# A change to a kernel

A Trainium2 kernel in Tile. Each change is traced through the code before it is run; then its result is given, and at the end why.

## The inputs

From the reference program:

~~~python
D_MODEL = 1024
BATCH = 1
SEQ = 1024
DEPTH = 1
HEAD_DIM = 64
N_FOX_HEADS = 8
N_SB_HEADS = 8
FOX_WIDTH = N_FOX_HEADS * HEAD_DIM
SB_WIDTH = N_SB_HEADS * HEAD_DIM
MIX_WIDTH = FOX_WIDTH + SB_WIDTH
IN_COLS = 3 * FOX_WIDTH + 3 * SB_WIDTH + N_FOX_HEADS
Q_BLOCK = 128
N_MEM = 256
N_MEM_HEADS = 4
MEM_HEAD_DIM = D_MODEL // N_MEM_HEADS
D_FF = ((8 * D_MODEL // 3 + 255) // 256) * 256
CONV_WIDTH = 3
EPS = 1e-6
kernel_name = "hybrid_fox_stickbreak_memxattn_convffn"
_drawn_inputs = setup_inputs
def setup_inputs(seed: int = 0) -> dict:
    key = jax.random.key(seed)
    ks = jax.random.split(key, 24)
    f32 = jnp.float32
    def nrm(k, shape, fan_in):
        return jax.random.normal(k, shape, f32) * (fan_in ** -0.5)
    def gain(k, shape):
        return 1.0 + 0.02 * jax.random.normal(k, shape, f32)
    return {
        "x": jax.random.normal(ks[0], (BATCH, SEQ, D_MODEL), f32),
        "mem": jax.random.normal(ks[1], (BATCH, N_MEM, D_MODEL), f32),
        "attn_norm_g": gain(ks[2], (DEPTH, D_MODEL)),
        "w_in": nrm(ks[3], (DEPTH, D_MODEL, IN_COLS), D_MODEL),
        "b_forget": jnp.linspace(1.0, 6.0, N_FOX_HEADS, dtype=f32)[None, :]
                    + 0.1 * jax.random.normal(ks[4], (DEPTH, N_FOX_HEADS), f32),
        "fox_out_g": gain(ks[5], (DEPTH, FOX_WIDTH)),
        "sb_out_g": gain(ks[6], (DEPTH, SB_WIDTH)),
        "w_out": nrm(ks[7], (DEPTH, MIX_WIDTH, D_MODEL), MIX_WIDTH),
        "xattn_norm_g": gain(ks[8], (DEPTH, D_MODEL)),
        "mem_norm_g": gain(ks[9], (DEPTH, D_MODEL)),
        "w_mq": nrm(ks[10], (DEPTH, D_MODEL, D_MODEL), D_MODEL),
        "w_mkv": nrm(ks[11], (DEPTH, D_MODEL, 2 * D_MODEL), D_MODEL),
        "w_mo": nrm(ks[12], (DEPTH, D_MODEL, D_MODEL), D_MODEL),
        "ffn_norm_g": gain(ks[13], (DEPTH, D_MODEL)),
        "w_up": nrm(ks[14], (DEPTH, D_MODEL, 2 * D_FF), D_MODEL),
        "conv_w": nrm(ks[15], (DEPTH, CONV_WIDTH, 2 * D_FF), CONV_WIDTH),
        "conv_b": 0.02 * jax.random.normal(ks[16], (DEPTH, 2 * D_FF), f32),
        "w_down": nrm(ks[17], (DEPTH, D_FF, D_MODEL), D_FF),
        "final_norm_g": gain(ks[18], (D_MODEL,)),
    }
def setup_inputs(seed=0):
    import zlib
    import numpy as np
    out = dict(_drawn_inputs(seed))
    spreads = {}
    factors = {'attn_norm_g': 2.669,
     'fox_out_g': 5.226,
     'sb_out_g': 5.088,
     'xattn_norm_g': 8.0,
     'mem_norm_g': 8.0,
     'ffn_norm_g': 4.772,
     'conv_b': 4.984,
     'final_norm_g': 2.903}
    for name, (base, spread) in spreads.items():
        noise = np.random.default_rng([zlib.crc32(name.encode()), seed]).standard_normal(out[name].shape)
        drawn = base * np.exp(spread * noise) if base else spread * noise
        out[name] = __import__('jax').numpy.asarray(drawn.astype(out[name].dtype))
    for name, factor in factors.items():
        out[name] = (out[name] * factor).astype(out[name].dtype)
    return out
~~~

## The kernel

This version passes the check below. Parts that the changes do not touch are left out, as marked.

~~~python
from bisect import insort
from contextlib import ExitStack
from heapq import heappop, heappush
import concourse.bass as bass
import concourse.tile as tile
from concourse import mybir
from concourse._compat import with_exitstack
from concourse.masks import make_identity
F32 = mybir.dt.float32
F32R = mybir.dt.float32r
BF16 = mybir.dt.bfloat16
AF = mybir.ActivationFunctionType
# ... lines 13 to 16 left out
P = 128
D = 1024
KC = D // P
S = 1024
TB = S // P
# ... lines 22 to 36 left out
class Step:
    def __init__(self, eng, length, f, after, take, give, at, late, lock, behind, seq):
        self.eng, self.length, self.f, self.after = eng, length, f, after
        self.take, self.give, self.at, self.late, self.lock, self.behind, self.seq = take, give, at, late, lock, behind, seq
        self.begin = self.end = None
class Plan:
    def __init__(self, bufs, ahead=None):
        self.bufs, self.steps, self.emitted, self.ahead = dict(bufs), [], 0, ahead
    def add(self, eng, length, f, after=(), take=(), give=(), at=0.0, late=200, lock=False,
            behind=None):
        s = Step(eng, length, f, list(after), list(take), list(give), at, late, lock, behind,
                 len(self.steps))
        self.steps.append(s)
        return s
# ... lines 51 to 60 left out
    def run(self):
        left = self.steps[self.emitted:]
        due = {e: [] for e in ("PE", "ACT", "DVE", "POOL", "DMA")}
        free, locked = dict.fromkeys(due, 0.0), dict.fromkeys(due, 0.0)
        followers, missing, order, ending = {}, {}, [], []
        for s in left:
            fore = [p for p in s.after if p.end is None]
# ... lines 68 to 73 left out
        while len(order) < len(left):
# ... lines 75 to 77 left out
            for eng, q in due.items():
                if free[eng] > now:
                    continue
                for n, (_, _, ready, s) in enumerate(q):
                    if ready > now or s.behind is not None and s.behind.begin is None:
# ... lines 83 to 89 left out
                    slow = s.lock and other and locked[other] > now
# ... lines 91 to 93 left out
                    if s.lock:
# ... lines 95 to 98 left out
                    heappush(events, s.end + s.late)
                    for f in followers.get(s.seq, ()):
                        missing[f.seq] -= 1
                        if not missing[f.seq]:
                            insort(due[f.eng], (f.at, f.seq, max(p.end + p.late * (self.ahead is None or p.eng != f.eng) for p in f.after), f))
# ... lines 104 to 114 left out
def hybrid_block(ctx, tc, x, mem, w, wf, pcol, bfg, fing, out):
    nc = tc.nc
    V, A, G, T = nc.vector, nc.scalar, nc.gpsimd, nc.tensor
# ... lines 118 to 147 left out
    def make_w(rp, wp):
        def get(i, eng=G, later=None):
            hi = wp.tile([P, 1024], F32R, tag="whi", name=f"whi{i}")
            lo = wp.tile([P, 1024], F32R, tag="wlo", name=f"wlo{i}")
            for c in (slice(0, 512), slice(512, 1024)):
                raw = rp.tile([P, 512], F32, tag="wraw", name=f"wraw{i}", bufs=3)
                in_turn("load", lambda: nc.sync.dma_start(raw, w[i, :, c]))
                if eng is A:
                    A.activation(hi[:, c], raw, AF.Copy)
                else:
                    in_turn("high", lambda: G.tensor_scalar(out=hi[:, c], in0=raw, scalar1=1.0, scalar2=0.0,
                                                            op0=ALU.mult, op1=ALU.add))
                def low(c=c, raw=raw):
                    in_turn("low", lambda: V.tensor_tensor(lo[:, c], raw, hi[:, c].bitcast(F32), op=ALU.subtract))
                if later is None:
                    low()
                else:
                    later.append(low)
            return hi, lo
# ... lines 167 to 171 left out
    def split(hi, lo, ps, scale):
        if isinstance(scale, float):
            A.activation(hi, ps, AF.Copy, scale=scale)
        else:
            A.activation(hi, ps, AF.Identity, scale=scale)
        V.scalar_tensor_tensor(out=lo, in0=ps, scalar=scale, in1=hi.bitcast(F32),
                               op0=ALU.mult, op1=ALU.subtract)
    def norm_half(src_tiles, gcol, hi, lo, pst, wk, n=4, tags=(("T", 2),), xtag="xn", eng=V, then=()):
# ... lines 180 to 190 left out
                G.tensor_scalar(out=t, in0=xs, scalar1=rs[:, j:j + 1], scalar2=0.0, op0=ALU.mult, op1=ALU.add)
            xn.append(t)
        if then:
            last_w["low"] = i_
        for f in then:
            f()
        for kc in range(KC):
            tg, nb = tags[kc % len(tags)]
            pt = pst.tile([P, 512], F32, tag=tg, name="ptn", bufs=nb)
            for j in range(n):
                T.transpose(pt[:, j * P:(j + 1) * P], xn[j][:, kc * P:(kc + 1) * P], ident)
            split(hi[kc], lo[kc], pt[:, :n * P], col(gcol + kc))
    ti = 0
    wp = ctx.enter_context(tc.tile_pool(name="wp", bufs=2, reuse_waits="tile"))
    getw = make_w(wp, wp)
    slot_pool = {}
    ta = ctx.enter_context(tc.tile_pool(name="ta", bufs=1, reuse_waits="tile"))
    pad = ctx.enter_context(tc.tile_pool(name="pad", bufs=1, side="right"))
    V.memset(pad.tile([P, 56], F32, name="pad"), 0.0)
    tb_ = ctx.enter_context(tc.tile_pool(name="tb", bufs=1, side="right", reuse_waits="tile"))
    sqp = ctx.enter_context(tc.tile_pool(name="sqp", bufs=1, reuse_waits="tile"))
    slot_pool.update({0: ta, 3: ta, 1: tb_, 2: tb_})
    def slot(k, nm, kc=KC, dt=F32R):
        t = slot_pool[k].tile([P, 4096], dt, tag=f"t{k}", name=nm)
# ... lines 215 to 220 stand in the diff
    def half(k, l, nm):
        return slot_list(k, nm + "h"), slot_list(l, nm + "l")
    def eight(nm, n):
        t = [qkp["f"].tile([P, 1024], F32R, tag=g, name=f"{nm}_{g}{i}", bufs=b)
             for g, b, i in (("q", 2, 0), ("q", 2, 1), ("k1", 2, 0), ("k1", 2, 1), ("k20", 1, 0))]
        v5 = vp.tile([P, 2, 1024], F32R, tag="v", name=nm + "_v0")
        v7 = vp.tile([P, 2, 1024], F32R, tag="v", name=nm + "_v1")
        t += [v5[:, 0, :], v5[:, 1, :], v7[:, 0, :]]
        w_ = 4096 // n
        t = [x_[:, c:c + w_] for x_ in t for c in range(0, 1024, w_)]
        return t[:n], t[n:]
    att = ExitStack()
    ps = att.enter_context(tc.tile_pool(name="ps", bufs=2, space=PSUM, reuse_waits="tile"))
    first_w, later = [], []
    hT = [half(0, 1, "h1_0"), half(2, 3, "h1_1")]
    with tc.tile_pool(name="nx", bufs=4, side="right", reuse_waits="tile") as nx:
        for th in range(2):
            xt = []
            for j in range(4):
                t = nx.tile([P, D], F32, tag="xin", name="xin")
                nc.sync.dma_start(t, x[(4 * th + j) * P:(4 * th + j + 1) * P, :])
                xt.append(t)
                if th == 0 and j % 2 == 1:
                    first_w.append(getw(ti, later=later))
# ... lines 245 to 261 left out
    qkp["s"] = att.enter_context(tc.tile_pool(name="qks", bufs=2, reuse_waits="tile"))
    pp = att.enter_context(tc.tile_pool(name="pp", bufs=1, reuse_waits="tile"))
    sw = att.enter_context(tc.tile_pool(name="sw", bufs=2, reuse_waits="tile"))
    def forget():
        wfr = sw.tile([P, 512], F32, tag="ost", name="wfr")[:, :8 * KC].rearrange("p (k c) -> p k c", k=KC)
        wft = sw.tile([P, 512], F32R, tag="ost", name="wft")
        wfh, wfl = [wft[:, i * 8 * KC:(i + 1) * 8 * KC].rearrange("p (k c) -> p k c", k=KC) for i in range(2)]
        nc.scalar.dma_start(wfr, wf)
        A.activation(wfh, wfr, AF.Copy)
        V.tensor_tensor(wfl, wfr, wfh.bitcast(F32), op=ALU.subtract)
        fz = sw.tile([8, S], F32, tag="aw", name="fz")
        fe = sw.tile([8, S], F32, tag="aw", name="fe")
        fc = pp.tile([8, S], F32, tag="p7", name="fc")
        for th in range(2):
            pf = ps.tile([P, 512], F32, tag="P", name="pf")
            for kc in range(KC):
                mm3(pf[:8, :], (wfh[:, kc, :], wfl[:, kc, :]),
                    (hT[th][0][kc], hT[th][1][kc]), kc == 0, kc == KC - 1)
            A.activation(fz[:, th * 512:(th + 1) * 512], pf[:8, :], AF.Identity, bias=bf)
        A.activation(fe, fz, AF.Abs)
        A.activation(fe, fe, AF.Exp, scale=-1.0)
        A.activation(fe, fe, AF.Ln, bias=1.0)
        V.tensor_scalar(out=fz, in0=fz, scalar1=-1.0, scalar2=0.0, op0=ALU.mult, op1=ALU.max)
        V.tensor_tensor_scan(out=fc, data0=fz, data1=fe, initial=0.0, op0=ALU.add, op1=ALU.add)
        nc.sync.dma_start(negc_d, fc)
# ... lines 287 to 293 stand in the diff
    def act(n):
        return 45 + n * 0.93
# ... lines 296 to 301 stand in the diff
            t["raw"] = sw.tile([P, 1024], F32, tag="aw", name=f"wraw{i}")
            nc.sync.dma_start(t["raw"], w[i])
        l_ = plan.add(DMA, 1800, load, [d_ for grp in groups[-4:] for d_ in grp.done], ["aw"], at=at, late=1800)
        out_ = []
        for n in range(2):
            tag, bufs = ("tl", NL) if key[1] + n < 2 else ("ost", 2)
            def high(n=n):
                t["hi"].append(sw.tile([P, 512], F32R, tag="pth", name=f"whi{i}", bufs=NT))
                A.activation(t["hi"][n], t["raw"][:, n * 512:(n + 1) * 512], AF.Copy)
            def low(n=n, tag=tag, bufs=bufs):
                t["lo"].append(sw.tile([P, 512], F32R, tag="ptl" if tag == "tl" else tag, name=f"wlo{i}", bufs=bufs))
                V.tensor_tensor(t["lo"][n], t["raw"][:, n * 512:(n + 1) * 512], t["hi"][n].bitcast(F32), op=ALU.subtract)
            h_ = plan.add(ACT, act(512), high, [l_] + chain[3] + out_[-2:-1], ["th"], at=at)
            out_ += [h_, plan.add(DVE, dve(512), low, [h_], [tag], at=at, lock=True)]
        return out_
# ... lines 317 to 325 stand in the diff
                    t["hi"] = wp.tile([P, 1024], F32R, tag="whi", name=f"whi{i}")
                A.activation(t["hi"][:, c], t["raw", n], AF.Copy)
            def low(n=n, c=c):
                if n == 0:
                    t["lo"] = wp.tile([P, 1024], F32R, tag="wlo", name=f"wlo{i}")
# ... lines 331 to 340 stand in the diff
        return [weights[i][a].rearrange("p (k c) -> p k c", k=k) for a in ("hi", "lo")]
    vdone, qkdone, rowdone = {}, {}, {}
    line = []
    def proj_v(pr, wi, pace, ready=None):
        pvs = {}
        def products(tb, k, kc0):
            if k == 0 and kc0 == 0:
                pvs[tb] = ps.tile([P, 512], F32, tag="P", name="pv")
            th, o = tb // 4, (tb % 4) * P
            wt = parts(wi + k, 4)
            for kc in (4 * k + kc0, 4 * k + kc0 + 1):
                mm3(pvs[tb][:, :256], (hT[th][0][kc][:, o:o + P], hT[th][1][kc][:, o:o + P]),
                    [t[:, kc % 4, :] for t in wt], kc == 0, kc == KC - 1)
        def high(tb):
            if pr not in vts:
                vts[pr] = [vp.tile([P, TB, 2, 2 * HD], F32R, tag="v", name=f"v{pr}{a}") for a in range(2)]
            p4 = pvs[tb][:, :256].rearrange("p (h d) -> p h d", h=4)
            for a in range(2):
                A.activation(vts[pr][a][:, tb, :, :HD], p4[:, 2 * a:2 * a + 2, :], AF.Copy)
        def low(tb):
            p4 = pvs[tb][:, :256].rearrange("p (h d) -> p h d", h=4)
            for a in range(2):
                V.tensor_tensor(vts[pr][a][:, tb, :, HD:], p4[:, 2 * a:2 * a + 2, :],
                                vts[pr][a][:, tb, :, :HD].bitcast(F32), op=ALU.subtract)
        h_ = []
        for tbs in ((0, 1), (2,), (3,), (4,), (5,), (6, 7)):
            for k in range(2):
                for tb in tbs:
                    for kc0 in (0, 2):
                        at = pace(6 * mm(256))
                        last = k == 1 and tb == 7 and kc0 == 2
                        line.append(plan.add(PE, 6 * mm(256), lambda tb=tb, k=k, kc0=kc0: products(tb, k, kc0),
                                             line[-1:] + ready[k], ["P"] * (k == 0 and kc0 == 0),
                                             ["hi", "hi", "lo", "lo"] * last, at=at))
                    if k == 1:
                        x_ = plan.add(ACT, 2 * act(128), lambda tb=tb: high(tb), [line[-1]] + h_,
                                      ["v", "v"] * (tb == 0), at=at - E_LEAD)
                        h_ = [x_]
                        vdone[pr, tb] = plan.add(DVE, 2 * dve(128), lambda tb=tb: low(tb), [x_], [], ["P"], at=at - E_LEAD)
    def proj_qk(kind, pr, wi, pace, ready):
# ... lines 381 to 401 left out
        def low(which, th):
# ... lines 403 to 410 left out
        for which in range(2):
            for th in range(2):
                for kc in range(KC):
                    at = pace(3 * mm(512))
                    line.append(plan.add(PE, 3 * mm(512), lambda which=which, th=th, kc=kc: products(which, th, kc),
                                         line[-1:] + ready[which], ["P"] * (kc == 0),
                                         ["hi", "lo"] * (th == 1 and kc == KC - 1), at=at))
                qkdone[kind, pr, which, th, "read"] = line[-1]
                rows = [rowdone[kind, pr - 1, a, g] for a in range(2) for g in range(2)] if pr else []
                h_ = plan.add(ACT, (2 + 2 * which) * act(512), lambda which=which, th=th: high(which, th), [line[-1]] + rows,
                              at=at - E_LEAD)
                qkdone[kind, pr, which, th] = [plan.add(DVE, 2 * dve(512), lambda which=which, th=th: low(which, th),
                                                        [h_], [], ["P"], at=at - E_LEAD)]
    def proj_mem(wi, pace, ready):
        cell = {}
        def room():
            mk_ = slot(1, "mk")
            mT_ = slot(0, "mT")
            mk.extend([mk_[:, :, a * NMEM:(a + 1) * NMEM] for a in range(2)])
            cell["mT"] = [[mT_[:, kc, a * NMEM:(a + 1) * NMEM] for kc in range(KC)] for a in range(2)]
            nc.sync.dma_start(mT_.rearrange("p k c -> p (k c)").bitcast(F32), mT_d.bitcast(F32))
        moved = plan.add(DMA, 100, room, [qkdone["s", 3, 1, 0, "read"]], at=0, late=8000)
# ... lines 433 to 440 left out
        def vals(nh, kc, mb):
            mT = cell["mT"]
            if kc == 0 and mb == 0:
                if nh == 0:
                    mv_ = slot(2, "mv", 4)
                    mv.extend([mv_[:, 2 * a:2 * a + 2, :] for a in range(2)])
# ... lines 447 to 450 left out
        def hi_lo(o, src, n, at):
            h_ = plan.add(ACT, act(n), lambda: A.activation(o()[0], src(), AF.Copy), [line[-1]], at=at - E_LEAD)
            plan.add(DVE, dve(n), lambda: V.tensor_tensor(o()[1], src(), o()[0].bitcast(F32), op=ALU.subtract),
                     [h_], [], ["P"], at=at - E_LEAD)
        for c in range(KC):
            for kc0 in range(0, KC, 2):
                at = pace(6 * mm(256))
                line.append(plan.add(PE, 6 * mm(256), lambda c=c, kc0=kc0: keys(c, kc0),
                                     line[-1:] + ready[c] + [moved], ["P"] * (kc0 == 0), ["hi", "lo"] * (kc0 == 6),
                                     at=at))
            hi_lo(lambda c=c: (mk[0][:, c, :], mk[1][:, c, :]), lambda c=c: cell["pk", c][:, :NMEM], NMEM, at)
        for nh in range(2):
            for kc in range(KC):
                for mb in range(2):
                    at = pace(3 * mm(512))
                    line.append(plan.add(PE, 3 * mm(512), lambda nh=nh, kc=kc, mb=mb: vals(nh, kc, mb),
                                         line[-1:] + ready[KC + 4 * nh + kc // 2], ["P", "P"] * (kc == 0 and mb == 0),
                                         ["hi", "lo"] * (kc % 2 and mb), at=at))
# ... lines 469 to 472 left out
    negcs, kindend, before, stored, rms = {}, [], [None, None], {}, []
    class Group:
# ... lines 475 to 477 left out
        def scores(self):
            kind, pr, a, g = self.kind, self.pr, self.a, self.g
            self.done = []
            for j in range(4):
# ... lines 482 to 486 left out
                need = qkdone[kind, pr, 0, g] + sum([qkdone[kind, pr, 1, th] for th in range(g + 1)], [])
                ms = []
                for n, (c0, w_) in enumerate(ch):
                    ms.append(plan.add(PE, 2 * mm(w_), lambda i=i, c_=c_, n=n, c0=c0, w_=w_:
                                       self.score(i, c_, n, c0, w_), need + ms,
                                       ["S"] + [f"p{i}", "fx" if kind == "f" else "aw"] * (n == 0), at=at,
                                       behind=before[0]))
                    before[0] = ms[-1]
                self.last_score = ms[-1]
                if kind == "f":
                    prev = [plan.add(POOL, 250, lambda i=i, c_=c_: self.fox0(i, c_), [negcs[2 * pr + a]["in"]], ["nm"],
                                     at=at - R_STEP, lock=True, behind=before[1])]
                    before[1] = prev[0]
                    for n, (c0, w_) in enumerate(ch):
                        last = n == len(ch) - 1
                        prev = [plan.add(DVE, 100 + dve(w_) + 130 * last + 175 * (last and w_ > P),
                                         lambda i=i, c_=c_, n=n, c0=c0, w_=w_: self.fox1(i, c_, n, c0, w_),
                                         prev + [ms[n]], [],
                                         ["S"] + ["nm"] * last + ["negc"] * (i == 7 and last), at=at)]
# ... lines 506 to 508 left out
                    o_ = plan.add(POOL, 100 + n0 * 1.05, lambda i=i, c_=c_: self.fox3(i, c_), [r_], [], ["fx"], at=at, lock=True)
                    last = e_
                else:
# ... lines 512 to 520 left out
                    o_ = plan.add(POOL, 200 + n0 * 2.3, lambda i=i, c_=c_: self.sb4(i, c_), [s_] + pos, [], ["aw"], at=at,
                                  lock=True)
                    last = ng[-1]
                self.done.append(o_)
# ... lines 525 to 577 left out
        def values(self):
            kind, pr, a, g, m = self.kind, self.pr, self.a, self.g, self.m
            nkb = 4 * g + 4
            t_, h_, l_, o_ = chain
            for kb in range(nkb):
# ... lines 583 to 588 left out
                l_ = [plan.add(DVE, dve(n), lambda kb=kb, n=n: self.low(kb, n), h_ + l_, ["tl"], ["T"], at=at)]
                o_ = [plan.add(PE, 2 * mm(n), lambda kb=kb, n=n: self.apply(kb, n), l_ + o_ + [vdone[pr, kb]],
                               ["O"] * (kb == 0), ["th", "tl"] + ["v"] * (kb == 7 and a == 1), at=at)]
            chain[:] = t_, h_, l_, o_
            e_ = plan.add(ACT, act(512), self.end1, o_, ["ost"] * (a == 0), at=at)
# ... lines 594 to 599 left out
            if not keep:
                z_ = plan.add(DMA, 200, self.end5, [y_], at=at, late=2000)
                stored.setdefault(kind, []).append(z_)
                plan.add(DMA, 0, lambda: None, [z_], [], ["th", "tl"], at=at)
            q_ = plan.add(ACT, act(512), self.end6, [y_], [], ["ost"] * (pr == 0), at=at)
            if pr > 0:
                q_ = plan.add(POOL if pr < 3 else DVE, 1280 if pr < 3 else dve(512), self.end7, [q_], [], ["ost"], at=at,
                              lock=True)
# ... lines 608 to 617 left out
            t = self.sp["th", kb] = sw.tile([P, 512], F32R, tag="pth", name="pth", bufs=NT)
            A.activation(t[:, 512 - n:], self.sp["pt", kb][:, 512 - n:], AF.Copy)
        def low(self, kb, n):
# ... lines 621 to 669 left out
    rsg = [const.tile([P, TB], F32, name=f"rsg{s}") for s in range(2)]
# ... lines 671 to 680 left out
        rsqrt_mean(r, r, 4, 512)
    k2s = {k: [qkp[k].tile([P, S], F32R, tag=f"k2{a}", name=f"k2{k}{a}", bufs=1) for a in range(2)] for k in KINDS}
    for k in KINDS:
        for a in range(2):
            (G if k == "f" else V).memset(k2s[k][a][(1 - a) * HD:(2 - a) * HD, :].bitcast(F32), 0.0)
    sqacc = {"f": sw.tile([P, S], F32, name="sqaccf", bufs=1), "s": sqp.tile([P, S], F32, tag="sq", name="sqaccs")}
    vts, qks, osts, mk, mv = {}, {}, {}, [], []
    mixS = room = None
    MIXED = 40
    QK, VAL, TAIL, FOX, LAST = 21.8, 22.5, 1.6, 8.044, (11.147, 13.376)
    share = [QK + VAL] + [7.66, 7.66, 7.66, 7.66, 8.46, 8.46, 8.46, 8.46, 8.06, 8.06, 8.06, 8.06, 8.46, 8.46, 8.46, 8.46, 8.06, 8.06, 8.06, 8.06, 8.46, 8.46, 8.46, 8.46, 10.755, 10.755, 10.755, 10.755, 14.818, 14.818, 14.818, 14.818]
    share.append(1e3)
    spot = [0, 0.0]
    def pace(length):
        while spot[1] >= share[spot[0]] * 1e3:
            spot[1] -= share[spot[0]] * 1e3
            spot[0] += 1
        at = spot[0] - 1 + spot[1] / (share[spot[0]] * 1e3)
        spot[1] += length
        return at
    def mixed_first(wi, pace, ready):
        m, xs, x_, moved = {}, {}, {}, {}
        def room(th, k):
            t = slot(k, f"mxf{th}")
# ... lines 705 to 711 stand in the diff
                                          [r_] + stored["f"][th::2], at=0, late=2600) for a in range(2)]
        def load_x(nh, t2):
            rows = slice(t2 * 2 * P, (t2 + 1) * 2 * P)
            xs[nh, t2] = sw.tile([P, D], F32, tag="negc", name="xs", bufs=2).rearrange("p (b c) -> p b c", b=2)
            nc.sync.dma_start(xs[nh, t2], x[rows, nh * 512:(nh + 1) * 512].rearrange("(b p) c -> p b c", p=P))
        def store_x(nh, t2):
            rows = slice(t2 * 2 * P, (t2 + 1) * 2 * P)
            nc.sync.dma_start(x1_d[rows, nh * 512:(nh + 1) * 512].rearrange("(b p) c -> p b c", p=P), xs[nh, t2])
        def products(key, nh, tb, kc):
            if kc == 0:
                xs["pm", nh, tb] = ps.tile([P, 512], F32, tag="P", name="pm")
            wt = weights[key]
            wt = [wt[a][kc % 2] if isinstance(wt[a], list) else wt[a][:, kc % 2 * 512:(kc % 2 + 1) * 512]
                  for a in ("hi", "lo")]
            c = slice(tb % 4 * P, (tb % 4 + 1) * P)
            mm3(xs["pm", nh, tb], [t[:, kc, c] for t in m[tb // 4]], wt, kc == 0, kc == 3)
        def add_x(nh, tb):
            t = xs[nh, tb // 2][:, tb % 2, :]
            V.scalar_tensor_tensor(out=t, in0=xs["pm", nh, tb], scalar=rsg[0][:, tb:tb + 1], in1=t,
                                   op0=ALU.mult, op1=ALU.add)
        keys = [wi + i for i in range(4)]
        for th, nh in ((0, 0), (0, 1), (1, 1), (1, 0)):
            kept = (th, nh) == (0, 1)
            if (th, nh) == (1, 0):
                at = spot[0] - 1 + spot[1] / (share[spot[0]] * 1e3) - W_LEAD - 1
                keys[:2] = [("late", i) for i in range(2)]
                ready[:2] = [prep_late(wi + i, at, keys[i]) for i in range(2)]
            b0 = 4 * th
            for tbs in ((b0, b0 + 1), (b0 + 2, b0 + 3)):
                for tb in tbs:
                    if tb % 2 == 0:
                        x_[nh, tb // 2] = plan.add(DMA, 900, lambda nh=nh, tb=tb: load_x(nh, tb // 2), [], ["negc"],
                                                   at=spot[0] - 2, late=2600)
                for kc, tb in [(2 * k + i, tb) for k in range(2) for tb in tbs for i in range(2)]:
# ... lines 746 to 748 left out
                    line.append(plan.add(PE, 3 * mm(512), lambda key=key, nh=nh, tb=tb, kc=kc: products(key, nh, tb, kc),
                                         line[-1:] + ready[2 * nh + kc // 2] + moved[th, kc], ["P"] * (kc == 0),
                                         ["hi", "lo"] * last, at=at))
                    if kc < 3:
                        continue
                    e_ = plan.add(DVE, dve(512), lambda nh=nh, tb=tb: add_x(nh, tb), [line[-1], x_[nh, tb // 2]] + rms[th:th + 1],
                                  [], ["P"], at=at - E_LEAD)
                    if tb % 2 == 1:
                        z_ = plan.add(DMA, 100, lambda nh=nh, tb=tb: store_x(nh, tb // 2), [e_], at=at, late=2000)
                        plan.add(DMA, 0, lambda: None, [z_], [], ["negc"], at=at)
    def load_negc(h, at):
        t = negcs[h] = {}
        def f():
            t["t"] = sw.tile([P, S], F32, tag="negc", name="negc", bufs=2)
            nc.sync.dma_start(t["t"], negc_d[h:h + 1, :].broadcast_to([P, S]))
        t["in"] = plan.add(DMA, 100, f, [], ["negc"], at=at, late=2600 if h else 9000)
# ... lines 765 to 774 left out
    for i in range(2):
        weights[i] = dict(zip(("hi", "lo"), first_w[i]))
    proj_v(0, 0, pace, [[], []])
    w0 = ready(2)
    mark = len(plan.steps)
    proj_qk("f", 0, 2, pace, w0)
    plan.emit((mark + len(plan.steps)) // 2)
    forget()
    plan.emit()
    for pr in range(4):
        for n, kind in enumerate(KINDS):
            if kind == "s":
                proj_qk("s", pr, wi, pace, ready(2))
            for grp in groups[8 * pr + 4 * n:8 * pr + 4 * n + 4]:
                if kind == "f" and grp.g == 0:
                    load_negc(2 * pr + grp.a, grp.m - 1.5)
                last = grp.scores()
            kindend.append(last)
            if pr == 3 and kind == "s":
                room = plan.add(DMA, 0, mixed_room, [rowdone["f", 3, a, 1] for a in range(2)], ["v", "v"], at=28)
                for kc in range(3):
                    for a in range(2):
                        plan.add(DMA, 1800, lambda a=a, kc=kc: nc.sync.dma_start(
                            mixS[a][kc].bitcast(F32), mix_d[a][4 + kc].bitcast(F32)), [room] + stored["s"], at=MIXED)
            for grp in groups[8 * pr + 4 * n:8 * pr + 4 * n + 4]:
                grp.values()
        if pr < 3:
# ... lines 802 to 807 stand in the diff
    order = plan.run()
    ordered = True
    with tc.manual_schedule(engines={ENG.PE, ENG.DVE, ENG.Activation, ENG.Pool, ENG.SP}):
        for f in order:
            f()
    ordered = False
    ti = 44
    def mixed_out(m, nh, evac):
        nonlocal ti
        wt2 = [[t.rearrange("p (k c) -> p k c", k=2) for t in getw(ti + a)] for a in range(2)]
        ti += 2
        for tbs in ((0, 1), (2,), (3,), (4,), (5,), (6, 7)):
            pm = {tb: ps.tile([P, 512], F32, tag="P", name="pm") for tb in tbs}
            for k in range(2):
                wt = wt2[k]
                for tb in tbs:
                    for kc in (2 * k, 2 * k + 1):
                        mm3(pm[tb], (m[0][kc][:, tb * P:(tb + 1) * P], m[1][kc][:, tb * P:(tb + 1) * P]),
                            (wt[0][:, kc % 2, :], wt[1][:, kc % 2, :]), kc == 0, kc == 3)
                    if k == 1:
                        evac(tb, slice(nh * 512, (nh + 1) * 512), pm[tb])
    att.close()
    cwp = ctx.enter_context(tc.tile_pool(name="cwp", bufs=1))
    cw = cwp.tile([P, 192], F32, name="cw")
# ... lines 832 to 835 left out
    xr = [x1p.tile([P, D], F32, tag=f"xr{tb}", name=f"xr{tb}") for tb in range(TB)]
    mid = ExitStack()
    wk = mid.enter_context(tc.tile_pool(name="wk", bufs=7, reuse_waits="tile"))
    ps = mid.enter_context(tc.tile_pool(name="ps2", bufs=3, space=PSUM, reuse_waits="tile"))
    wrk = mid.enter_context(tc.tile_pool(name="wrk", bufs=1, reuse_waits="tile"))
    waiting = []
# ... lines 842 to 860 left out
    for th in range(2):
# ... lines 862 to 873 left out
                pq = ps.tile([P, 512], F32, tag="P", name="pqm", bufs=3)
# ... lines 875 to 912 left out
        po = ps.tile([P, 512], F32, tag="P", name="pom", bufs=3)
# ... lines 914 to 916 left out
    add, sub = ALU.add, ALU.subtract
# ... lines 918 to 921 left out
    omw = [slot(k, f"om0{n_}").rearrange("p k c -> p (k c)") for k, n_ in ((3, "h"), (0, "l"))]
# ... lines 923 to 935 left out
    mid_plan = Plan({"P": 3, "S": 3, "T": 2, "hi": 0, "lo": 0, "raw": 3, "xn": 3, "m0": 1, "m1": 1}, AHEAD)
    on = mid_plan.add
    MM, ROUND, LOW, SUM, STORE, ADD = 3 * 232, act(512), dve(512), 1300, 700, 6000
# ... lines 939 to 950 left out
    def values_steps():
        cell, evs, chain_ = {}, [], []
        for h in range(4):
            need = []
            for mb in range(2):
# ... lines 956 to 960 left out
                def low(h=h, mb=mb):
                    V.tensor_tensor(cell["hl", h, mb][1], cell["pt", mb], cell["hl", h, mb][0].bitcast(F32), op=sub)
                at = 4 * h + 0.5 * mb
                chain_ = [on(PE, 436, turn, chain_, ["T"], ["xn"] * mb, at=at, late=200)]
                h_ = on(ACT, ROUND, high, chain_, [f"m{mb}"], at=at)
                l_ = on(DVE, LOW, low, [h_], [], ["T"], at=at)
                need += [h_, l_]
            for cc in range(2):
# ... lines 969 to 987 left out
                made[("s3", "s4")[q], f] = on(DVE, LOW, plus_low, [h_], at=at + 3, lock=True)
# ... lines 989 to 993 left out
    def accumulate(name, dst, src, after, at):
        accs[name] = on(POOL, STORE, lambda: onto_a(dst, src), after, at=at, late=ADD)
        return accs[name]
    wmo_steps = []
    def weight_steps(i):
        out_ = []
        for n, c in enumerate((lo_, hi_)):
            def load(n=n, c=c):
                wmo[i, "raw", n] = wp.tile([P, 512], F32, tag="wraw", name=f"wraw{to + i}", bufs=3)
                nc.sync.dma_start(wmo[i, "raw", n], w[to + i, :, c])
            def high(n=n, c=c):
                if n == 0:
                    wmo[i] = [wp.tile([P, 1024], F32R, tag="whi", name=f"whi{to + i}")]
                A.activation(wmo[i][0][:, c], wmo[i, "raw", n], AF.Copy)
            def low(n=n, c=c):
                if n == 0:
                    wmo[i].append(wp.tile([P, 1024], F32R, tag="wlo", name=f"wlo{to + i}"))
                V.tensor_tensor(wmo[i][1][:, c], wmo[i, "raw", n], wmo[i][0][:, c].bitcast(F32), op=sub)
            b_ = wmo_steps[-1:] or [[None] * 3]
            at = 6
            l_ = on(DMA, 100, load, [], ["raw"], at=at, late=2600, behind=b_[0][0])
            h_ = on(ACT, ROUND, high, [l_], ["hi"] * (n == 0), at=at, behind=b_[0][1])
            o_ = on(DVE, LOW, low, [h_], ["lo"] * (n == 0), ["raw"], at=at, lock=True, behind=b_[0][2])
            wmo_steps.append([l_, h_, o_])
            out_ += [h_, o_]
# ... lines 1019 to 1021 left out
    for s in range(2):
        for j in range(4):
            for k in range(2):
# ... lines 1025 to 1033 left out
                chain_ = [on(PE, 2 * MM, prod, chain_ + ready_mo[2 * s + k], ["S"] * (k == 0),
                             ["hi", "lo"] * (j == 3), at=at)]
# ... lines 1036 to 1039 left out
            after = chain_
            if s == 0:
                u_steps.append(on(ACT, ROUND, evac_u, chain_, at=at))
                after = u_steps[-1:]
                u_steps[-1].give.append("S")
                accumulate(("u", j), xr[j][:, hi_], u[j], after, 45)
            else:
                lo_steps.append(on(DVE, LOW, evac_lo, after, [], ["S"], at=at))
                accumulate(("ul", j), xr[j][:, lo_], u[j], lo_steps[-1:], 40)
    wr = slot(1, "mow", dt=F32).rearrange("p k c -> p (k c)")
# ... lines 1050 to 1052 left out
    loads = [on(DMA, 100, lambda t=t, i=i: nc.sync.dma_start(t, w[to + i]), at=8 + n / 10, late=9000 + 2300 * n)
# ... lines 1054 to 1057 left out
    t1s = [on(DVE, LOW, tt(V, b11[f], b12[f], b11[f], sub), [loads[f // 2], loads[2 + f // 2]], at=24 + f, lock=True)
           for f in range(4)]
    t3s = [on(DVE, LOW, tt(V, b12[f], b12[f], b22[f], sub), [loads[4 + f // 2], t1s[f]], at=22 + 2.7 * f, lock=True)
           for f in range(4)]
    split_steps = {}
    def mo_steps(k, va, vb, na, nb, tags, at0):
        banks_, chain_ = {}, []
        for f in range(4):
            o = {}
            pool, tg = (wk, ("xn", "xn")) if f % 2 else (wp, ("whi", "wlo"))
            take = ("xn", "xn") if f % 2 else ("hi", "lo")
            need = []
            at = at0 + 2.8 * f
            for m, (v, n_) in enumerate(((va, na), (vb, nb))):
# ... lines 1072 to 1074 left out
                def low(m=m, v=v, f=f, o=o):
                    V.tensor_tensor(o[m][1], v[f], o[m][0].bitcast(F32), op=sub)
                h_ = on(ACT, ROUND, high, n_[f], [take[m]], at=at - 2)
                l_ = on(DVE, LOW, low, [h_], at=at - 2, lock=True)
                split_steps.setdefault((k, m), []).append(l_)
                need += [h_, l_]
# ... lines 1081 to 1092 left out
    finals = {(j, c): [] for j in range(TB) for c in range(2)}
    def outs(k, j, tag, *parts_, after=()):
        last = [split_steps[k, "out"][j], *after]
# ... lines 1096 to 1104 left out
    u7 = [outs(7, j, "PSTP"[j], ([], add_to(u[j], o7, j)), after=[accs["u", j], accs["ul", j]])[0] for j in range(4)]
# ... lines 1106 to 1110 left out
    for j in range(4):
        def copy(j=j):
            A.activation(a22n12[j], o5[j], AF.Copy)
        c_ = on(ACT, ROUND, copy, [split_steps[5, "out"][j]] + [accs["s4x", i] for i in range(2)], at=outs_at)
        outs(5, j, "STPS"[j], ([(j, 1)], add_to(xr[j][:, hi_], o5, j)), after=[c_])
        finals[4 + j, 1].append(accumulate(("p5", j), xr[4 + j][:, hi_], a22n12[j], [c_], 58))
    for a in range(2):
        for i in range(2):
            accumulate(("s2", a, i), s1t[i], om_pair(a, 0, i),
                       split_steps[5, 0][2 * i:2 * i + 2] + ([accs["s2", 0, i]] if a else []), 50 + a)
    t2s = [on(DVE, LOW, tt(V, b11[f], b22[f], b11[f], sub), [split_steps[5, 1][f]], at=58 + f, lock=True) for f in range(4)]
    t4s = [on(DVE, LOW, tt(V, b21[f], b21[f], b11[f], sub), [loads[6 + f // 2], t2s[f]], at=58 + f, lock=True)
           for f in range(4)]
    o3 = mo_steps(3, s3, b22, each([accs["s4x", i] for i in range(2)], 2), [[loads[4 + f // 2]] for f in range(4)], "PSPS", 53)
    outs_at = 64.5
    for j in range(4):
        outs(3, j, "PSPS"[j], ([(j, 1)], add_to(xr[j][:, hi_], o3, j, sub, True)))
    o6 = mo_steps(6, s1, b11, each([accs["s2", 1, i] for i in range(2)], 2), [[t_] for t_ in t2s], "PSPS", 64)
    outs_at = 75.5
    for j in range(4):
        l_ = outs(6, j, "PSPS"[j], ([(j, 1)], add_to(xr[j][:, hi_], o6, j)), ([], add_to(u[j], o6, j)), after=[u7[j]])
        for n, c in ((1, hi_), (0, lo_)):
            finals[4 + j, n].append(accumulate(("v", j, c.start), xr[4 + j][:, c], u[j], l_, 74))
    o4 = mo_steps(4, a22, b21, [[made["a22", 0, f]] for f in range(4)], [[t_] for t_ in t4s], "PSPS", 75)
    outs_at = 86
    for j in range(4):
        outs(4, j, "PSPS"[j], ([(4 + j, 0)], add_to(xr[4 + j][:, lo_], o4, j)))
# ... lines 1138 to 1145 stand in the diff
    def lazy(name, make):
        if name not in tiles:
            tiles[name] = make()
        return tiles[name]
    def b_views(q):
        return lazy(("b", q), lambda: views(slot((3, 0)[q], ("b11", "b21")[q]).rearrange("p k c -> p (k c)"), 8))
    free_b22 = split_steps[3, 1] + t2s
    def xn_tile(th, j):
        if th and j > 1:
            return lazy("xv", lambda: vp.tile([P, 2, D], F32, tag="v", name="xnv"))[:, j - 2, :]
        return wk.tile([P, D], F32, tag="xn", name="xn")
    ssr = [[small.tile([P, 4], F32, tag=g, bufs=2, name=g) for g in ("ss", "rs")] for _ in range(2)]
    xns, spills = {}, {}
    def norm_steps(th, at):
        out_ = []
        ss, rs = ssr[th]
        for j in range(4):
            row = 4 * th + j
            def square(c, j=j, row=row):
                A.activation(b22[j], xr[row][:, (lo_, hi_)[c]], AF.Square, scale=D ** -0.5, accum_out=(ss, rs)[c][:, j:j + 1])
            def mean(j=j):
                V.tensor_scalar(out=ss[:, j:j + 1], in0=ss[:, j:j + 1], scalar1=rs[:, j:j + 1], scalar2=EPS,
                                op0=add, op1=add)
            def power(j=j):
# ... lines 1170 to 1179 left out
            spills[row] = on(DMA, 100, lambda row=row: nc.sync.dma_start(x2_d[row * P:(row + 1) * P, :], xr[row]),
                             finals[row, 0] + finals[row, 1], at=at + j, late=3500)
# ... lines 1182 to 1189 left out
    for kc in range(KC):
# ... lines 1191 to 1193 left out
        def plain(kc=kc, cell=cell):
            f1[kc] = views(lazy(("f1", kc // 2), lambda: retile(kc // 2, f"f1{kc // 2}")), 2)[kc % 2]
# ... lines 1196 to 1198 left out
        def low(kc=kc, cell=cell):
# ... lines 1200 to 1202 left out
        at = 80 + 0.5 * kc
        t_ = on(PE, 436, turn, norm0, ["T"], ["xn"] * 4 * (kc == KC - 1), at=at)
        free = [accs["s2", a, i] for a in range(2) for i in range(2)] + [made["s4", f] for f in range(4)]
        h_ = on(ACT, 45 + ROUND, high, [t_] + free, at=at)
        l_ = on(DVE, 650, low, [h_], at=at)
        f_steps[kc] = on(ACT, 45 + ROUND, plain, [t_, l_, spills[kc // 2]], [], ["T"], at=at)
        b_steps[kc] = [h_, l_]
    ops = [{}, {}]
    tmp = []
    def op_tile(e, o):
        def make():
            if o in ("a11", "a12"):
                return pairs(wp.tile([P, 1024], F32R, tag="whi" if o == "a11" else "wlo", name=f"{o}{e}"))
            if e == 0 and o != "s4":
                t = lazy("ops0", lambda: slot(1, "ops").rearrange("p k c -> p (k c)"))
# ... lines 1218 to 1229 left out
    def load_gate(n):
        t = retile((2 * n) % 3, f"wg{n}")
        nc.sync.dma_start(t, w[up0 + 2 * n])
        raws[n] = views(t, 2)
    def load_val(n):
        t = retile((2 * n + 1) % 3, f"wv{n}")
        nc.sync.dma_start(t, w[up0 + 2 * n + 1])
        raws[n] = raws[n] + views(t, 2)
# ... lines 1238 to 1278 left out
    def load_steps(n, after, takes, at):
        i = up0 + 2 * n
        def gate():
            wraws[n, 0] = views(sqp.tile([P, 1024], F32, tag="sq", name="raw_g"), 2) if n == 0 else tmp[:2]
            for k in range(2):
                nc.sync.dma_start(wraws[n, 0][k], w[i, :, k * 512:(k + 1) * 512])
        def val():
            if n == 0:
                wraws[n, 1] = [wrk.tile([P, 512], F32, tag=g, name="raw_" + g) for g in ("pth1", "ptl1")]
            else:
                wraws[n, 1] = views(wk.tile([P, D], F32, tag="xn", name="raw_v1"), 2)
            for k in range(2):
                nc.sync.dma_start(wraws[n, 1][k], w[i + 1, :, k * 512:(k + 1) * 512])
        return [on(DMA, 200, f_, a_, t_, at=at_, late=3500)
                for f_, a_, t_, at_ in zip((gate, val), after, takes, at)]
    def high_low(n, o, src, after, at, eng, take=()):
# ... lines 1295 to 1299 left out
        h_ = on(eng, ROUND if eng == ACT else 640, high, after, take, at=at, lock=eng == POOL)
        l_ = on(DVE, LOW, lambda: V.tensor_tensor(ops[n][o][1], src(), ops[n][o][0].bitcast(F32), op=sub), [h_],
                at=at, lock=True)
        op_steps[n, o] = [h_, l_]
        return [h_, l_]
    def gate_steps(n, g_, after, at):
        for k, o in enumerate(("a11", "a12")):
            high_low(n, o, lambda k=k: wraws[n, 0][k], [g_] + after, at + k, POOL, [("hi", "lo")[k]])
    def sum_steps(n, g_, v_, at, free, take):
        def total(dst, a, b, op, after, at):
            return [on(POOL, SUM, lambda: G.tensor_tensor(dst(), a(), b(), op=op), after, at=at, lock=True)]
# ... lines 1311 to 1323 left out
    mo_raw = [q_ for l_ in wmo_steps for q_ in l_]
    g0, v0 = load_steps(0, ([evs[7]], [evs[7]]), (["m0"], ["m1"]), (60, 61))
    tmps = on(DMA, 0, lambda: tmp.extend(wp.tile([P, 512], F32, tag="wraw", name=f"tmp{i}", bufs=3) for i in range(3)),
              mo_raw, ["raw"] * 3, at=60, late=0)
# ... lines 1328 to 1332 left out
    def rest(i):
        if i < 10:
            g, b = (("q", 2), ("q", 2), ("k1", 2), ("k1", 2), ("k20", 1))[i // 2]
            return lazy(("rest", i // 2), lambda: views(qkp["f"].tile([P, 1024], F32R, tag=g, name=f"bt_{g}", bufs=b), 2))[i % 2]
        n = (i - 10) // 4
        return lazy(("restv", n), lambda: views(vp.tile([P, 2, 1024], F32R, tag="v", name=f"bt_v{n}")
                                                .rearrange("p k c -> p (k c)"), 4))[(i - 10) % 4]
    def t_view(q, i):
        if q == "t1":
            return lazy("t1", lambda: views(slot(2, "t1").rearrange("p k c -> p (k c)"), 8))[i]
        if q == "t2":
            return lazy("t2", lambda: sum([views(qmp.tile([P, 2, 512], F32R, tag=f"qm{a}", name=f"t2{a}{n}")
# ... lines 1345 to 1347 left out
        return rest(n) if n < 22 else lazy("t4x", lambda: views(wk.tile([P, D], F32R, tag="xn", name="t4x"), 2))[n - 22]
    def t_plain(q, k):
        if q == "t1":
            return views(lazy(("t1", k // 2), lambda: retile(4 + k // 2, f"t1f{k // 2}")), 2)[k % 2]
        return views(lazy(("t2", k // 2), lambda: retile(6, "t2f0") if k < 2 else
                          wk.tile([P, D], F32, tag="xn", name="t2f1")), 2)[k % 2]
    def t_split(q, k, src, after, at, take=()):
        def high():
            A.activation(t_view(q, k), src(), AF.Copy)
        def low():
            V.tensor_tensor(t_view(q, 4 + k), src(), t_view(q, k).bitcast(F32), op=sub)
        h_ = on(ACT, ROUND, high, after, take, at=at)
        t_steps[q, k] = [h_, on(DVE, LOW, low, [h_], at=at, lock=True)]
# ... lines 1361 to 1371 left out
    for k in range(4):
# ... lines 1373 to 1379 left out
        def low(k=k):
# ... lines 1381 to 1384 left out
        h_ = on(ACT, 45 + ROUND, high, [x_] + kept, at=92 + k)
        t_steps["b22", k] = [h_, on(DVE, 650, low, [h_, y_], [], ["T"], at=92.5 + k)]
        t_steps["t2f", k] = y_
        t_split("t2", k, lambda k=k: t_plain("t2", k), [y_] + split_steps[4, 1] + split_steps[3, 1], 93 + k)
        if k % 2:
            for q in range(2):
                def onto_f1(q=q, i=k // 2):
                    onto_a(tiles["f1", 2 * q + i], tiles["t2", i])
                accs["t", q, k // 2] = on(POOL, STORE, onto_f1, [t_steps["t2f", k - 1], y_] + [f_steps[4 * q + k - 1], f_steps[4 * q + k]],
                                          at=93 + k - 10, late=ADD)
# ... lines 1395 to 1398 left out
    on(DMA, 0, lambda: None, [accs["t", q, 1] for q in range(2)] + t_steps["t2", 2] + t_steps["t2", 3], [], ["xn"], at=90, late=0)
# ... lines 1400 to 1423 left out
    for k, op, q, tag, at in (("p5", "s1", "t1", "P", 96), ("p6", "s2", "t2", "S", 99), ("p3", "s4", "b22", "T", 102),
                              ("p7", "s3", "t3", "P", 105), ("p4", "a22", "t4", "S", 108)):
# ... lines 1426 to 1431 left out
    t1, t2, b22, t3, t4 = [[t_view(q, i) for i in range(8)] for q in ("t1", "t2", "b22", "t3", "t4")]
# ... lines 1433 to 1481 left out
    for k in (1, 3, 0):
        t = slot(k, f"dn{k}", dt=F32).rearrange("p k c -> p (k c)")
# ... lines 1484 to 1486 left out
    t = slot(2, "dn2", dt=F32).rearrange("p k c -> p (k c)")
# ... lines 1488 to 1500 left out
    hv = [h_ for t in vq + qq for h_ in views(t, 2)]
    B22, A22 = hv[:H], hv[H:]
    with ExitStack() as behind:
        for l_ in first_loads[:2 * 8]:
            behind.enter_context(tc.issue_after(l_.ins))
# ... lines 1506 to 1511 left out
    res = [h_ for t in res for h_ in views(t, 2)]
# ... lines 1513 to 1525 left out
    def op_tile(nm):
        tag = ("whi" if nm == "a" else "wlo") if step % 2 == 0 else "xn"
        pool = wp if step % 2 == 0 else wk
        return pairs(pool.tile([P, 1024], F32R, tag=tag, name=f"op{nm}"))
    def dn_product(fa, fb, held=0, done=None, ready=None, in_order=False):
# ... lines 1531 to 1536 left out
        for f in range(H):
            oa, ob = op_tile("a"), op_tile("b")
            step += 1
            for dst, src in ((oa, fa), (ob, fb)):
                with ExitStack() as behind:
                    for ins in queue:
                        behind.enter_context(tc.issue_after(ins))
                    low = split_op(dst, src(f), A)
                if in_order:
                    queue[:] = last_round[0], low
# ... lines 1547 to 1562 left out
    with ExitStack() as behind:
        for l_ in second_loads[:22]:
            behind.enter_context(tc.issue_after(l_.ins))
# ... lines 1566 to 1570 left out
    tq = [wp.tile([P, 512], F32, tag="wraw", name=f"tq{i}", bufs=3) for i in range(3)]
# ... lines 1572 to 1597 left out
    rows = [None] * TB
# ... lines 1599 to 1678 left out
def kernel(**inputs):
# ... lines 1680 to 1687 left out
    for name, a in laid.items():
        a = _np.ascontiguousarray(a)
        arrays[f"in_{name}_dram"] = a
        args.append(nc.dram_tensor(f"in_{name}_dram", a.shape, _mybir.dt.from_np(a.dtype), kind="ExternalInput").ap())
    args.append(nc.dram_tensor("out_0_dram", (S, D), _mybir.dt.float32, kind="ExternalOutput").ap())
# ... lines 1693 to 1696 left out
~~~

## The check

Each version is built for the chip and then run in the instruction-level simulator with its race detector on. The run must end, and the outputs must be finite and agree with the reference within bounds. A version can fail by a data race, a semaphore race, a deadlock, NaN or inf, wrong values, a read of memory that it has not written, or a refusal by the build. The simulator fills memory that was never written with NaN and refuses most reads of bytes that still belong to an earlier tile. Tile gives a tile its slot at its first write; tiles of one tag take their slots in the order in which the code first writes them, while other ready work may be reordered; a deadlock over slots is found when the kernel is built.

## Change 1, to the kernel above

~~~diff
--- before.py
+++ after.py
@@ -215,6 +215,8 @@
         return t.rearrange("p (k c) -> p k c", k=kc)
     qkp = {"f": ctx.enter_context(tc.tile_pool(name="qkf", bufs=2, reuse_waits="tile"))}
     vp = ctx.enter_context(tc.tile_pool(name="vp", bufs=3, reuse_waits="tile"))
+    def views(t, n):
+        return [t[:, i * 512:(i + 1) * 512] for i in range(n)]
     def slot_list(k, nm, kc=KC):
         t = slot(k, nm, kc)
         return [t[:, i, :] for i in range(kc)]
@@ -287,7 +289,7 @@
     NT, NL = 4, 3
     R_STEP, T_OFF, T_LEN, W_LEAD, E_LEAD = 0.296, 0.698, 0.645, 1.126, 0.136
     plan = Plan({"P": 2, "S": 3, "T": 2, "O": 1, "th": NT, "tl": NL, "aw": 2, "ost": 2, "fx": 4, "raw": 3, "nm": 2,
-                 "hi": 0, "lo": 0, "negc": 2, "v": 3} | {f"p{i}": 1 for i in range(TB)})
+                 "hi": 0, "lo": 0, "rx": 0, "negc": 2, "v": 3} | {f"p{i}": 1 for i in range(TB)})
     PE, ACT, DVE, POOL, DMA = "PE", "ACT", "DVE", "POOL", "DMA"
     def mm(n):
         return max(120, 40 + n * 0.39)
@@ -296,6 +298,7 @@
     def dve(n):
         return 75 + n * 1.07
     weights, prepared, chain = {}, [], [[], [], [], []]
+    RX, rx, rx_end = range(26, 38), [], []
     def prep_late(i, at, key):
         t = weights[key] = {"hi": [], "lo": []}
         def load():
@@ -317,9 +320,13 @@
     def prep(i, at):
         t = weights[i] = {}
         out_ = []
+        raw = "rx" if i in RX else "raw"
         for n, c in enumerate((slice(0, 512), slice(512, 1024))):
             def load(n=n, c=c):
-                t["raw", n] = wp.tile([P, 512], F32, tag="wraw", name=f"wraw{i}", bufs=3)
+                if raw == "rx":
+                    t["raw", n] = rx[(2 * i + n) % 8]
+                else:
+                    t["raw", n] = wp.tile([P, 512], F32, tag="wraw", name=f"wraw{i}", bufs=3)
                 in_turn("load", lambda: nc.sync.dma_start(t["raw", n], w[i, :, c]))
             def high(n=n, c=c):
                 if n == 0:
@@ -331,10 +338,12 @@
                 in_turn("low", lambda: V.tensor_tensor(t["lo"][:, c], t["raw", n], t["hi"][:, c].bitcast(F32),
                                                        op=ALU.subtract))
             b_ = prepared[-1:] or [[None] * 3]
-            l_ = plan.add(DMA, 900, load, [], ["raw"], at=at, late=1800, behind=b_[0][0])
+            l_ = plan.add(DMA, 900, load, [], [raw], at=at, late=1800, behind=b_[0][0])
             h_ = plan.add(ACT, act(512), high, [l_], ["hi"] * (n == 0), at=at, behind=b_[0][1])
-            o_ = plan.add(DVE, dve(512), low, [h_], ["lo"] * (n == 0), ["raw"], at=at, lock=True, behind=b_[0][2])
+            o_ = plan.add(DVE, dve(512), low, [h_], ["lo"] * (n == 0), [raw], at=at, lock=True, behind=b_[0][2])
             prepared.append([l_, h_, o_])
+            if raw == "rx":
+                rx_end[:] = [o_]
             out_ += [h_, o_]
         return out_
     def parts(i, k):
@@ -705,7 +714,7 @@
             m[th] = [t[:, 4 * a:4 * a + 4, :] for a in range(2)]
         def load(th, a, kc):
             nc.sync.dma_start(m[th][a][:, kc, :].bitcast(F32), mix_d[a][kc][:, th * 512:(th + 1) * 512].bitcast(F32))
-        for th, k, after in ((0, 3, [qkdone["s", 3, 1, 1, "read"]]), (1, 0, line[-1:])):
+        for th, k, after in ((0, 3, rx_end), (1, 0, line[-1:])):
             r_ = plan.add(DMA, 0, lambda th=th, k=k: room(th, k), after, at=0, late=500)
             for kc in range(4):
                 moved[th, kc] = [plan.add(DMA, 900, lambda th=th, a=a, kc=kc: load(th, a, kc),
@@ -802,6 +811,7 @@
             proj_qk("f", pr + 1, wi, pace, ready(2))
             proj_v(pr + 1, wi, pace, ready(2))
         else:
+            plan.add(DMA, 0, lambda: rx.extend(views(slot(3, "rx", dt=F32).rearrange("p k c -> p (k c)"), 8)), [qkdone["s", 3, 1, 1, "read"]], [], ["rx"] * 8, at=0)
             room.after.append(proj_mem(wi, pace, ready(16)))
             mixed_first(wi, pace, ready(4))
     ENG = mybir.EngineType
@@ -1138,8 +1148,6 @@
         finals[j, 1].append(accs["u", j])
         finals[j, 0].append(accs["ul", j])
     ti = to + 8
-    def views(t, n):
-        return [t[:, i * 512:(i + 1) * 512] for i in range(n)]
     def retile(k, nm, dt=F32):
         return x1p.tile([P, D], dt, tag=f"xr{k}", name=nm)
     tiles = {}
~~~

### Trace

1. The diff, hunk by hunk.
 - `views` moves up, next to `slot_list`. It cuts a tile into 512-column pieces.
 - `Plan` gains a token kind `"rx": 0`.
 - `RX = range(26, 38)`, `rx = []` and `rx_end = []` are new.
 - `prep`: for i in RX the raw half comes from `rx[(2 * i + n) % 8]`, not from a tile of tag `wraw`.
 - `prep`: the load takes `[raw]`, the low step gives `[raw]`, and `rx_end` keeps the latest low step.
 - `mixed_first`: the room in slot 3 (tag `t3`) now follows `rx_end` in place of the last projection read.
 - pr == 3: a new DMA step of length 0 makes tile `rx` in slot 3 after `qkdone["s", 3, 1, 1, "read"]` and gives eight `"rx"` tokens.
 - The late definition of `views` goes.

2. Which weights are in RX? `proj_v(0, 0, ...)` and `proj_qk("f", 0, 2, ...)` use 0 to 3. Each of pr 0, 1, 2 uses two for `"s"`, two for the next `"f"` and two for the next v. That covers 4 to 21. pr 3 `"s"` uses 22 and 23. `ready(16)` then covers 24 to 39 and `ready(4)` covers 40 to 43, which agrees with `ti = 44`. RX is therefore 12 of the 16 memory weights. 24 and 25 keep `wraw`, as do 38 and 39. No projection weight needs the new tokens.

3. Can the token wait close a cycle? The tokens come from a step that follows `qkdone["s", 3, 1, 1, "read"]`, a PE step needing weights 22 and 23. Their loads stand ahead of 26 in the `behind` chain and take `"raw"`. Weight 26's load waits for PE work that does not need it. Weights 38 to 43 sit behind it, and the "s" projection needs none of those either. `behind` asks only that the earlier step has begun. No cycle arises here.

4. Is `rx` filled before it is indexed? The list is empty until the new lambda runs. `load` for 26 takes `"rx"`, whose count starts at 0 and rises only through the new step (eight) and through lows of RX weights, which come after their loads. The new step is therefore emitted before load 26, and `rx[4]` exists. Its body is called in emission order, `for f in order: f()`. The `take` code itself is left out; `"hi": 0` and `"lo": 0` have the same form, with tokens given by steps.

5. Buffer rotation. Weight 26 halves: (52 + 0) % 8 = 4, then 5. Weight 27: 6, 7. Weight 28: 0, 1. Weight 29: 2, 3. Weight 30: 60 % 8 = 4, 5, the first reuse. Weight 37: 74 % 8 = 2, 3. There are 24 halves, three per piece, in strict rotation. The ninth load needs a ninth token, which only the first low (26, n = 0) gives, since lows are chained by `behind`. That low follows its own high, `[h_]`. Piece 4 has thus been read by both ACT and DVE in plan order before load 30 is emitted. On the chip, the order of the DMA write after those two reads is not a matter of queue position. The pieces are views of one tile, so the tracked write-after-read edges give the semaphore waits.

6. Do those waits in the in-order SP queue hang? Each waited-for high and low was emitted before the load that overwrites its piece. They depend on earlier loads and on `hi`/`lo` tokens given by earlier memory products. The wait points backwards in emission order.

7. Are the bytes of slot 3 free when `rx` is made? `hT = [half(0, 1, ...), half(2, 3, ...)]`, so slot 3 holds the low part of hT[1]. Its readers are `forget`, `proj_v` and `proj_qk`. `line.append(plan.add(PE, ..., line[-1:] + ...))` chains all projection products. The last one is which = 1, th = 1, kc = 7 of `"s"`, 3, and that is exactly the step named. `proj_mem` reads `cell["mT"]`, which is in slot 0, not hT. The old room in slot 3 waited on the same step. The new tile's first write also waits for the old tile's release.

8. Shape and dtype. `slot(3, "rx", dt=F32)` is [128, 4096] viewed as p 8 512, and is flattened again. `views(..., 8)` gives columns 0 to 4095 in eights of 512, 2 KiB each, 16 KiB in all and none past the tile. `w[i, :, c]` is 512 fp32 columns. `A.activation(t["hi"][:, c], t["raw", n], AF.Copy)` reads SBUF fp32 and writes F32R as before. The DVE subtract has two SBUF inputs, both starting at partition 0, so the different-quadrant hazard in the Trainium skill's "VectorE: DVE Perf Modes" does not apply. The tag's size is unchanged, so no SBUF is added.

9. Can `mxf0` overtake `rx`? The room (0, 3) now follows `rx_end`. Is it empty when read? The arguments `ready(16)` and `ready(4)` are evaluated before the body of `mixed_first`. The body of `ready` is left out, but `proj_mem` concatenates `ready[c]` into `after`, so the steps exist by then, 37's among them. `plan.add` copies with `list(after)`, and `rx_end[:] = [o_]` last ran for 37, n = 1. The later `prep_late` calls do not touch it.

10. Does that single step cover all users of `rx`? It is the last low. Earlier lows began before it on DVE, each after its load and high. All rx accesses are hence emitted before `room(0, 3)`. The `mxf0` tile's first write comes from `nc.sync.dma_start(m[th][a][:, kc, :]...)`, later than every first use of `rx`. Tag `t3` is first written in the order hT, rx, mxf0, and later `om0h`. The release of `rx` waits for its accessors, so unfinished ACT or DVE reads still hold the slot.

11. New cycle through `mxf0`? Low 37 needs `hi`/`lo` tokens from memory products. Those need `[moved]` of `proj_mem`, which uses slots 0 and 1 after the th = 0 key read, and the banks `"P"`. None needs the th = 0 mixed tile. The first mixed products come after the memory products in `line`. `rx_end` is therefore reachable. The delay costs time at most.

12. Return to `wraw`. Weights 38 and 39 take `"raw"` again. Lows of 24 and 25 gave theirs back, and the tile order under the tag follows the load chain. The RX weights neither take nor give `"raw"`, so the count stays balanced at three. `raw` is fixed per call of `prep`, so the closures see the right string.

13. `views` has the same body in its new place and is now visible to the pr == 3 lambda. Its later users (`b_views`, `load_gate`) still find it. Whether an unprinted line rebinds `rx` cannot be seen.

14. Weighing. Arithmetic is unchanged: the same words are loaded, rounded and subtracted. The riskiest access is the first DMA into slot 3 over hT[1] low, closed by `[qkdone["s", 3, 1, 1, "read"]]` and the tile release. Next is the takeover by `mxf0`, closed by `rx_end`. Residual risk lies in the unprinted token code and in `ready`. The forecast is that the version passes.

Verdict before the run: it passes the check (chance of passing: 88 in 100).

### Result

The version passed the check.

## Why change 1 passed

A near version deadlocked:

~~~text
DeadlockException: Deadlock detected!
Tile rx_6264 (needed by I-6282, InstDMACopy from kernel.py::328) is waiting for a slot of tag 't3' of pool 'ta' (bufs=1); all of that tag's slots are held by rx_6263.
Tile pk_6404 (needed by I-6405, InstMatmult from kernel.py::169) is waiting for a slot of tag 'P' of pool 'ps' (bufs=2); all of that tag's slots are held by pk_6268, pk_6343.
If the tiles on a line above must be live at the same time, raise bufs= for their tag or give some of them another tag.
  line 1701, in kernel: with _tile.TileContext(nc, schedule_with_timeline_sim=True) as tc:
~~~

From that version to this one:

~~~diff
--- before.py
+++ after.py
@@ -216,4 +216,6 @@
     qkp = {"f": ctx.enter_context(tc.tile_pool(name="qkf", bufs=2, reuse_waits="tile"))}
     vp = ctx.enter_context(tc.tile_pool(name="vp", bufs=3, reuse_waits="tile"))
+    def views(t, n):
+        return [t[:, i * 512:(i + 1) * 512] for i in range(n)]
     def slot_list(k, nm, kc=KC):
         t = slot(k, nm, kc)
@@ -297,5 +299,5 @@
         return 75 + n * 1.07
     weights, prepared, chain = {}, [], [[], [], [], []]
-    RX, rx, rx_end = range(26, 40), [], []
+    RX, rx, rx_end = range(26, 38), [], []
     def prep_late(i, at, key):
         t = weights[key] = {"hi": [], "lo": []}
@@ -810,5 +812,5 @@
             proj_v(pr + 1, wi, pace, ready(2))
         else:
-            plan.add(DMA, 0, lambda: rx.extend(slot(3, "rx", 8, F32)[:, i, :] for i in range(8)), [qkdone["s", 3, 1, 1, "read"]], [], ["rx"] * 8, at=0)
+            plan.add(DMA, 0, lambda: rx.extend(views(slot(3, "rx", dt=F32).rearrange("p k c -> p (k c)"), 8)), [qkdone["s", 3, 1, 1, "read"]], [], ["rx"] * 8, at=0)
             room.after.append(proj_mem(wi, pace, ready(16)))
             mixed_first(wi, pace, ready(4))
@@ -1147,6 +1149,4 @@
         finals[j, 0].append(accs["ul", j])
     ti = to + 8
-    def views(t, n):
-        return [t[:, i * 512:(i + 1) * 512] for i in range(n)]
     def retile(k, nm, dt=F32):
         return x1p.tile([P, D], dt, tag=f"xr{k}", name=nm)
~~~

The place that could most easily break is how often `slot(3, ...)` runs. `slot` calls `slot_pool[k].tile(...)` every time, and pool `ta` has `bufs=1`. The passing step calls it once: `views(slot(3, "rx", dt=F32).rearrange("p k c -> p (k c)"), 8)` evaluates its argument first, then cuts one tile into eight pieces. `prep` may then use `rx[(2 * i + n) % 8]` in rotation.

The near version ran `rx.extend(slot(3, "rx", 8, F32)[:, i, :] for i in range(8))`. That creates eight tiles of tag `t3`, one piece taken from each. The message shows the result: rx_6264, needed by the copy I-6282, waits while rx_6263 holds the only slot. A tile is released after its last access. The rotation returns to each index four weights later, so the earlier tile still has accesses that stand behind the next tile's first load in the `behind` chain and on the in-order SP queue. Likely the two are `rx[4]` and `rx[5]`, which weight 26 loads first; the message gives no indices. The wait of pk_6404 for a `P` bank is likely a consequence: the ACT and DVE reads that would free pk_6268 and pk_6343 probably stand behind work that the blocked load holds up.

The deciding rule, one live tile per slot of a tag, comes from the message and the code. The versions also differ in `RX`, which ends at 38 rather than 40; that does not change how many tiles of tag `t3` are made. The earlier place of `views` also matters, because the lambda runs in `for f in order: f()`, before the old definition.

On a chip. No chip run of this version is shown, and a pass in the simulator leaves that open.

The trace in hindsight. The forecast was right. Step 8, with "flattened again" and "16 KiB in all", together with step 5's "The pieces are views of one tile", decided it. The recount agrees: 12 weights give 24 halves, three per piece; weight 30 is the first to reuse pieces 4 and 5; weight 37 lands on 2 and 3. Steps 2, 4 and 9 rested on the left-out bodies of `ready` and of the token code; the clean build and run settle for the simulator that the tokens arrive and that `rx_end` is filled. Step 13's doubt about a rebinding of `rx` is settled likewise. Step 8 did not ask how many tiles the expression creates, which is what separates the two versions.

To carry over. When a change carves a rotating set of buffers out of a `bufs=1` tag, count how many times the allocating call runs: a generator that calls it once per piece creates rival tiles, and reuse across them can deadlock.
